# A change to a kernel

A Trainium2 kernel in raw Bass. Each change is traced through the code before it is run; then its result is given, and at the end why.

## The inputs

From the reference program:

~~~python
D_MODEL = 1024
BATCH = 1
SEQ = 1024
DEPTH = 1
DEC_BATCH = 8
DEC_SEQ = 1
PAST_LEN = 8192
PAGE_SIZE = 128
D_MIX = D_MODEL
D_HGRN = D_MIX // 2
D_S5 = D_MIX - D_HGRN
HGRN_HEAD_DIM = 128
HGRN_HEADS = D_HGRN // HGRN_HEAD_DIM
HGRN_CHUNK = 64
S5_GROUP_CH = 16
S5_GROUPS = D_S5 // S5_GROUP_CH
S5_STATE = 64
D_FF = ((8 * D_MODEL // 3 + 127) // 128) * 128
CONV_W = 3
D_IN_PROJ = 4 * D_HGRN + D_S5
ALPHA = (2 * DEPTH) ** 0.25
BETA = (8 * DEPTH) ** -0.25
LN_EPS = 1e-5
RMS_EPS = 1e-6
F_FLOOR = 1e-20
kernel_name = "hymba_hgrn2_s5_convffn_deepnorm_step"
~~~

The reference program's inputs, by name, type and shape:

~~~text
x_prompt: float32 [1, 1024, 1024]
x_sample: float32 [8, 1, 1024]
state_hgrn: float32 [1, 8, 4, 128, 128]
state_s5_re: float32 [1, 8, 32, 64]
state_s5_im: float32 [1, 8, 32, 64]
cache_ffn_conv: float32 [1, 8, 2, 5632]
w_in: float32 [1, 1024, 2560]
hgrn_lb_logits: float32 [1, 512]
hgrn_norm_g: float32 [1, 128]
s5_lambda_re: float32 [1, 32, 64]
s5_lambda_im: float32 [1, 32, 64]
s5_log_dt: float32 [1, 32]
s5_b_re: float32 [1, 32, 64, 16]
s5_b_im: float32 [1, 32, 64, 16]
s5_c_re: float32 [1, 32, 16, 64]
s5_c_im: float32 [1, 32, 16, 64]
s5_d: float32 [1, 512]
w_glu: float32 [1, 512, 512]
w_out: float32 [1, 1024, 1024]
ln1_g: float32 [1, 1024]
ln1_b: float32 [1, 1024]
w_ffn_up: float32 [1, 1024, 5632]
ffn_conv_w: float32 [1, 3, 5632]
ffn_conv_b: float32 [1, 5632]
w_ffn_down: float32 [1, 2816, 1024]
ln2_g: float32 [1, 1024]
ln2_b: float32 [1, 1024]
~~~

## The kernel

This version passes the check below. Parts that the changes do not touch are left out, as marked.

~~~python
import concourse.bass as bass
from concourse import mybir
from contextlib import ExitStack
F32 = mybir.dt.float32
F32R = mybir.dt.float32r
ALU = mybir.AluOpType
ACT = mybir.ActivationFunctionType
P = 128
D = 1024
KD = D // P
TP = 1024
NS = 8
T = TP + NS
NB = 3
CW = T // NB
HEADS = 4
CH = 128
NC = TP // CH
FF = 2816
JT = FF // P
G = 32
GC = G // HEADS
PR = GC // 2
SS = 64
L = 8
NL = TP // L
UC = NS + NL + NS
HC = NS + 1 + NL
ALPHA = 2.0 ** 0.25
LN_EPS = 1e-5
RMS_EPS = 1e-6
F_FLOOR = 1e-20
PARTS = [(0, 8), (8, 7), (15, 7)]
# ... lines 34 to 36 left out
INV_TWO_PI = 0.15915494309189535
ROUND = 12582912.0
PI_SAFE = 3.1415925
U_N, F_N, GLU_N, OUT_N, FFN_N = 0, 4, 16, 20, 28
Y_GROUPS = [(0, 2, 4), (6,), (1, 3, 5), (7,)]
LEVELS = [1, 2, 4, 8, 16, 32, 64]
def unit_of(kind, h):
    return F_N + 3 * h + kind
DIRECT = (14, 15)
def rows_of(n):
    if n < GLU_N:
        return list(range(KD))
    if n < OUT_N:
        return list(range(HEADS))
    return list(range(HEADS, KD)) + list(range(HEADS))
PART = 1.32
LO_BEGIN, LO_END = 11, OUT_N + 2
LO_AFTER = 2
SLOTS = [
    ("1", "1", "1", "1 load+", "1 s0 vb0", "sig+ 1 vb1", "1 a+", "1 b+"),
    ("1 kt", "1 kv", "1 o save 1", "ms0 1 load+ ms1", "s0 ms2 1 vb0", "vb1 sig+ fin 1", "1 a+ y", "1 b+ gelu0"),
    ("1 kt gelu1", "1 kv", "1 o save 1", "ms0 1 load+ ms1 gelu2", "s0 ms2 1 vb0 gelu3", "vb1 q3 sig+ fin 1", "1 a+", "1 b+ glu"),
    ("1 kt", "1 kv", "1 o save 1", "ms0 1 ms1", "s0 ms2 1 vb0", "vb1 fin 1", "1", "1 z mix0 mix1 mix2 out"),
]
TAIL = "kt 1 kv 2 o save 3 ms0 ms1 2 ms2 2 fin mix3 2"
def order():
    o, queue = [], []
    def unit(n, parts=None):
        last = len(rows_of(n)) - 1
        return [(1.32, [("part", n, i)] + ([("unit", n)] if i == last else []) +
                 ([("z", n - 1 - GLU_N)] if GLU_N < n < OUT_N and i == 1 else []))
                for i in (range(last + 1) if parts is None else parts)]
    def put(us):
        while us > 0 and queue:
            if (queue[0][1][-1] == ("unit", DIRECT[0]) and ("o", 1) not in o or
                    queue[0][1][-1] == ("unit", DIRECT[1]) and ("fin", 1) not in o):
                return
            t, steps = queue.pop(0)
            o.extend(steps)
            us -= t
    def before(*step):
        while queue and step not in o:
            put(0.1)
    def run(step, h):
# ... lines 81 to 89 left out
        elif step in ("a+", "b+"):
# ... lines 91 to 95 left out
        elif step in ("kt", "kv", "o", "fin"):
# ... lines 97 to 103 left out
        elif step == "y":
            before("part", DIRECT[1], HEADS - 1)
            o.extend([("y_load", 0), ("y_load", 1)])
        elif step[:4] == "gelu":
            c = int(step[4])
            o.append(("gelu", c))
            if c < 2:
                o.append(("y_load", c + 2))
        elif step == "glu":
            for n in range(GLU_N, OUT_N):
                queue.extend(unit(n))
        elif step == "z":
            before("unit", OUT_N - 1)
            o.extend([("z", HEADS - 1), ("mix_load", 0)])
        elif step[:3] == "mix":
            c = int(step[3])
            o.append(("mix", c))
            if c < 2:
                o.append(("mix_load", c + 1))
        elif step == "out":
            queue.extend(unit(OUT_N, range(KD - 1)) + unit(OUT_N + 1, range(KD - 1)))
        else:
            raise ValueError(step)
    queue += unit(0) + unit(1)
    o.append(("s5_param", 0))
    put(100)
    o.append(("wv", 0))
    queue += unit(2) + unit(3)
    later = [p for n in range(F_N, DIRECT[0]) for p in unit(n)]
# ... lines 133 to 159 left out
    for step in TAIL.split():
# ... lines 161 to 167 left out
def with_splits(o):
    out, due = [], []
    for s in o:
        out.append(s)
        if s[0] in ("part", "level", "values", "kt", "kv", "o"):
            due = [(n, left - 1) for n, left in due]
            while due and due[0][1] <= 0:
                out.append(("lo", due.pop(0)[0]))
        if s[0] == "unit" and LO_BEGIN <= s[1] + 2 < LO_END:
            due.append((s[1] + 2, LO_AFTER))
    assert not due
    return out
ORDER = order()
# ... lines 181 to 189 left out
        elif s[0] in ("vb", "ms"):
            names.append(s)
        elif s[0] in parts:
            names += [s + (x,) for x in parts[s[0]]]
    return {name: (i % 2, i // 2) for i, name in enumerate(names)}
USES = bank_uses()
class Lane:
    def __init__(self, eng, own):
        self.eng, self.own, self.count, self.last = eng, own, {}, None
    def __call__(self, ins, event=None, by=1):
        if isinstance(event, tuple):
            ins.then_inc(event[0], by)
            self.last = event
            return event
        sem = self.own if event is None else event
        ins.then_inc(sem, by)
        key = id(sem)
        self.count[key] = self.count.get(key, 0) + by
        self.last = (sem, self.count[key])
        return self.last
    def sync(self, token=None):
        token = token or self.last
        if token:
            self.eng.wait_ge(*token)
def layer(nc, xT, w_units, w_v, w_glu, w_out, w_up, w_dn, s5q, s5p, dskip, lbl, normg, lnp, convp, s0, cache_old,
          yT, hp, s5st, cache_new, hs, cache_row0):
    ctx = ExitStack()
    with ctx:
        def sb(name, shape, dt=F32, c=ctx):
            return c.enter_context(nc.sbuf_tensor(name, shape, dt))
        def sem(name):
            return ctx.enter_context(nc.semaphore(name))
        XH, XL = sb("XH", [P, KD, T], F32R), sb("XL", [P, KD, T], F32R)
# ... lines 223 to 231 left out
        psum = ctx.enter_context(nc.psum_tensor("psum", [P, 8, 512], F32))
# ... lines 233 to 235 left out
        st = [sb(f"st{i}", [P, GC * (NS + NL)], F32, ph1) for i in range(3)]
        pa = ExitStack()
        WVH, WVL = sb("WVH", [P, KD, 512], F32R, pa), sb("WVL", [P, KD, 512], F32R, pa)
        U = sb("U", [P, GC, UC], F32, pa)
        TM = sb("TM", [P, GC, P], F32, pa)
        BT = [sb(f"BT{i}", [P, PR, P], F32, pa) for i in range(2)]
        prm = [sb(f"prm{i}", [P, 320], F32, pa) for i in range(2)]
        lam = sb("lam", [P, 3, G // 2], F32, pa)
        CA = [sb(f"CA{i}", [P, PR, L + 1, 16], F32, pa) for i in range(2)]
        E = sb("E", [P, 2, PR, NL], F32, pa)
        PW = sb("PW", [P, 2, G // 2, L + 1], F32, pa)
# ... lines 247 to 249 left out
        KS = sb("KS", [16, GC, P], F32, pa)
# ... lines 251 to 256 left out
        WB = [H5[i][:, :, NS + 1:NS + 1 + NL] for i in range(2)]
        pa.close()
        pb = ExitStack()
        FZ, Q = [sb(f"FZ{i}", [P, T], F32, pb) for i in range(2)], [sb(f"Q{i}", [P, T], F32, pb) for i in range(2)]
        SG, K = [sb(f"SG{i}", [P, T], F32, pb) for i in range(2)], [sb(f"K{i}", [P, T], F32, pb) for i in range(2)]
        QP = [sb(f"QP{i}", [P, TP], F32, pb) for i in range(2)]
        DP = [sb(f"DP{i}", [P, TP], F32, pb) for i in range(2)]
        SC = [sb(f"SC{i}", [P, NC, CH], F32, pb) for i in range(2)]
        KTQ = sb("KTQ", [P, T], F32, pb)
        KT = KTQ[:, 0:TP].rearrange("p (c n) -> p c n", c=NC)
        S_all = sb("S_all", [P, NC + 1, P], F32, pb)
        S0 = sb("S0", [P, NS, P], F32, pb)
        O = sb("O", [P, T], F32, pb)
        sel = sb("sel", [NS, NS, P], F32, pb)
        gbuf = sb("gbuf", [P, T], F32, pb)
        gel = [st[1][:, 0:T], gbuf[:, :]]
        pb.close()
        ph1.close()
        R = sb("R", [P, KD, T])
# ... lines 276 to 281 left out
        AH, AL = sb("AH", [P, PARTS[0][1], T], F32R), sb("AL", [P, PARTS[0][1], T], F32R)
# ... lines 283 to 286 left out
        uscr = nc.dram_tensor("uscr", [HEADS, P, T], F32).ap()
        fscr = nc.dram_tensor("fscr", [3 * HEADS, P, T], F32).ap()
        yscr = nc.dram_tensor("yscr", [HEADS, P, GC * (NS + NL)], F32).ap()
        oscr = nc.dram_tensor("oscr", [HEADS, P, T], F32).ap()
        def sems(names):
            return (sem(x) for x in names.split())
        def two(name):
            return [sem(f"{name}{i}") for i in range(2)]
        loaded = two("loaded")
# ... lines 296 to 304 left out
        wv_hi, wv_lo, x_used = sems("wv_hi wv_lo x_used")
        st_out = [sem(f"st_out{i}") for i in range(3)]
        prm_in, (lam_in, u_in, t_in) = two("prm_in"), sems("lam_in u_in t_in")
        p_dt, p_e, p_ang, p_sin, wb_ready, ca_ready, k_ready = sems("p_dt p_e p_ang p_sin wb_ready ca_ready k_ready")
        h5_ready, ys_out, s5_full, s5_out = sems("h5_ready ys_out s5_full s5_out")
        fq_in, (sg_in, s0_in, hp_saved, hs_saved) = two("fq_in"), sems("sg_in s0_in hp_saved hs_saved")
        sig_done, sg_done, kf_ready, qp_ready, lv_ready = sems("sig_done sg_done kf_ready qp_ready lv_ready")
        sf_ready, sq_ready, rms_e, o_full, o_out = sems("sf_ready sq_ready rms_e o_full o_out")
        y_in, (g_ready, g_hi, g_lo) = two("y_in"), sems("g_ready g_hi g_lo")
        z_ready, z_hi, z_lo, oa_in, m_hi, m_lo = sems("z_ready z_hi z_lo oa_in m_hi m_lo")
        xt_in, (racc_ready, xc_ready, sq_done, sq_mm) = two("xt_in"), sems("racc_ready xc_ready sq_done sq_mm")
        mean_mm = sem("mean_mm")
        var_e, t_ready, x1_hi, y_out = sems("var_e t_ready x1_hi y_out")
        x1_lo = two("x1_lo")
        cp_in, cache_out = two("cp_in"), two("cache_out")
        halo, u_full, h0_ready, conv_done, silu_done = sems("halo u_full h0_ready conv_done silu_done")
        a_ready, a_hi, a_lo, row0_out = sems("a_ready a_hi a_lo row0_out")
        block = ctx.enter_context(nc.Block())
        def banks(slot):
            return psum[:, 3 * slot:3 * slot + 3, 0:CW]
# ... lines 325 to 327 left out
        def b3(ap):
            return ap.rearrange("p (b n) -> p b n", b=NB)
        def evacuated(n):
            return evac[n % 2], n // 2 + 1
        def filled(name):
            b, k = USES[name]
            return fill[b], k + 1
        def freed(name):
            b, k = USES[name]
            return free[b], k + 1
        def decay(h, m):
            if m == 1:
                return FZ[h % 2][:, 0:TP]
            return DP[h % 2][:, TP - 2 * TP // m:TP - TP // m]
        def static_source(n):
            if n < GLU_N:
                return w_units[n], KD * P
            if n < OUT_N:
                return w_glu[n - GLU_N], HEADS * P
            return w_out[n - OUT_N], KD * P
        def stored(i, n):
            return st_out[i], 16 * len([m for m in range(min(n, DIRECT[0])) if m % 3 == i])
        @block.sync
        def _(sp):
            def load_weights(n, slot, src, width):
                if not isinstance(n, int) or n >= 2:
                    sp.wait_ge(lo_done, n - 1)
                sp.dma_start(raw[slot][:, 0:width], src).then_inc(loaded[slot], 16)
            def load_x(k):
                if k >= 3:
                    sp.wait_ge(x_lo, k - 2)
                sp.dma_start(st[k % 3][:, 0:T], xT[k]).then_inc(x_in[k % 3], 16)
            def load_wv(k):
                s = k % 4
                if k >= 4:
                    sp.wait_ge(wv_lo, k - 3)
                sp.dma_start(wv_st[s], w_v[k]).then_inc(wv_in[s], 16)
            def store_unit(n):
                sp.wait_ge(*evacuated(n))
                dst = uscr[n] if n < F_N else fscr[n - F_N]
                sp.dma_start(dst, st[n % 3][:, 0:T]).then_inc(st_out[n % 3], 16)
            def load_u(c):
                sp.wait_ge(st_out[c % 3], 16 * (c // 3 + 1))
                if c == 0:
                    sp.wait_ge(consts, 1)
                else:
                    sp.wait_ge(*filled(("s5_y", c - 1, 3)))
                v = uscr[c].rearrange("(g j) n -> j g n", j=16)
                for s in range(L):
                    sp.dma_start(U[16 * s:16 * s + 16, :, NS:NS + NL], v[:, :, NL * (7 - s):NL * (8 - s)]).then_inc(u_in, 16)
                sp.dma_start(U[16 * 7:16 * 8, :, 0:NS], v[:, :, TP:T]).then_inc(u_in, 16)
                sp.dma_start(U[0:16, :, NS + NL:UC], v[:, :, TP:T]).then_inc(u_in, 16)
# ... lines 380 to 387 left out
            for src, dst in ((lbl, lbt[:, 0, :]), (normg, ng[:, :]), (lnp, ln_sb[:, :, :]), (dskip, dk[:, :])):
                sp.dma_start(dst, src).then_inc(small_in, 16)
            for c in range(2):
                sp.dma_start(prm[c][:, :], s5p[c]).then_inc(prm_in[c], 16)
# ... lines 392 to 397 left out
            for step in ORDER:
# ... lines 399 to 429 left out
                elif kind == "hp_load":
# ... lines 431 to 434 left out
                    for i, dst in enumerate((FZ, Q)):
                        n = unit_of(i, c)
                        if n not in DIRECT:
                            sp.wait_ge(*stored(n % 3, n + 1))
                            sp.dma_start(dst[c % 2][:, :], fscr[n - F_N]).then_inc(fq_in[c % 2], 16)
                    if c:
                        n = unit_of(2, c - 1)
# ... lines 442 to 445 left out
                elif kind == "s0_load":
# ... lines 447 to 449 left out
                    else:
                        sp.wait_ge(hs_saved, 16 * c)
                        sp.wait_ge(*filled(("o", c - 1, "s")))
                    sp.dma_start(S0[:, :, :], s0[:, c].rearrange("b d e -> d b e")).then_inc(s0_in, 16)
                elif kind == "save":
                    sp.wait_ge(*freed(("vb", c, 1)))
                    sp.dma_start(hs[:, c].rearrange("b d e -> d b e"), S0[:, :, :]).then_inc(hs_saved, 16)
                    sp.wait_ge(*freed(("kv", c, 1)))
                    sp.dma_start(hp[c], S_all[:, NC, :]).then_inc(hp_saved, 16)
                elif kind == "fin" and c < HEADS - 1:
                    sp.wait_ge(o_full, c + 1)
                    sp.dma_start(oscr[c], O[:, :]).then_inc(o_out, 16)
                elif kind == "y_load":
                    if c < 2:
                        sp.wait_ge(*stored((0, 2)[c], DIRECT[0]))
                    else:
                        sp.wait_ge(g_ready, c - 1)
                    v = yscr[c].rearrange("(t j) (g n) -> j g t n", j=16, g=GC)
                    for g in range(GC):
                        sp.dma_start(st[2 * (c % 2)][16 * g:16 * g + 16, :].rearrange("p (t n) -> p t n", t=L),
                                     v[:, g]).then_inc(y_in[c % 2], 16)
                elif kind == "mix_load":
                    sp.wait_ge(g_lo, HEADS)
                    sp.wait_ge(o_out, 16 * (c + 1))
                    if c >= 1:
                        sp.wait_ge(m_lo, c)
                    sp.dma_start(st[0][:, 0:T], oscr[c]).then_inc(oa_in, 16)
                elif kind == "mix" and c == HEADS - 1:
                    sp.wait_ge(m_lo, HEADS)
                    sp.wait_ge(hp_saved, 16 * HEADS)
                    sp.wait_ge(hs_saved, 16 * HEADS)
                    for m in range(2):
                        sp.dma_start(xt[m][:, :], xT[m]).then_inc(xt_in[m], 16)
            def conv_params(j0, i, s, first):
                if not first:
                    sp.wait_ge(conv_done, 2 * (j0 + i) + s - 1)
                sp.dma_start(cp[s][:, :], convp[bass.ds(2 * (j0 + i) + s, 1)].rearrange("a p n -> p (a n)")).then_inc(cp_in[s], 16)
            def store_cache(j):
                for s in range(2):
                    sp.wait_ge(u_full, 2 * j + s + 1)
                    sp.dma_start(cache_new[bass.ds(2 * j + s, 1)].rearrange("a p n -> p (a n)"), ub[s][:, TP:2 + T]).then_inc(cache_out[s], 16)
            n0 = FFN_N
            for j0, nk in PARTS:
                def pair(i, first=False):
                    for s in range(2):
                        load_weights(n0 + 2 * i + s, s, w_up[bass.ds(2 * (j0 + i) + s, 1)].rearrange("a p n -> p (a n)"), KD * P)
                        conv_params(j0, i, s, first)
                    if not first:
                        store_cache(j0 + i - 1)
# ... lines 499 to 523 left out
        def _(act):
            me = Lane(act, act_own)
            def exp_and_ln():
                act.preload_act_table_set("natural_log_exp_and_others")
            def split_hi(n, count, slot, width):
                act.wait_ge(loaded[slot], 16 * count)
                if not isinstance(n, int) or n >= 2:
                    act.wait_ge(mm_done, n - 1)
                me(act.activation(wh[slot][:, 0:width], raw[slot][:, 0:width], ACT.Copy), hi_done)
# ... lines 533 to 541 left out
            def use(name):
                b, k = USES[name]
                act.wait_ge(fill[b], k + 1)
                return psum[:, 6 + b, :], (free[b], k + 1)
            for step in ORDER:
                kind, c = step[0], step[1]
                if kind == "unit":
# ... lines 549 to 576 left out
                    elif c < OUT_N:
                        m = c - GLU_N
                        if m:
                            act.wait_ge(z_ready, m)
                        else:
                            act.wait_ge(g_lo, HEADS)
                        me(act.activation(b3(st[1][:, 0:T]), banks(s), ACT.Sigmoid), evacuated(c))
                        exp_and_ln()
                    split_hi(c + 2, h + 2, s, static_source(c + 2)[1] if c + 2 < FFN_N else KD * P)
                elif kind == "z":
                    act.wait_ge(z_ready, c + 1)
                    me(act.activation(XH[:, HEADS + c, :], st[2][:, 0:T], ACT.Copy), z_hi)
                elif kind == "values":
# ... lines 590 to 645 left out
                elif kind == "gelu":
                    act.wait_ge(y_in[c % 2], 16 * GC * (c // 2 + 1))
                    if c >= 2:
                        act.wait_ge(g_lo, c - 1)
                    elif c == 0:
                        act.wait_ge(x_used, 1)
                        act.wait_ge(*stored(1, DIRECT[0]))
                    src = st[2 * (c % 2)][:, :].rearrange("p (t n) -> p n t", t=L)
                    out = gel[c % 2]
                    me(act.activation(out[:, 0:TP].rearrange("p (n t) -> p n t", t=L), src[:, NS:NS + NL, :], ACT.Gelu))
                    me(act.activation(out[:, TP:T], src[:, 0:NS, 0], ACT.Gelu), g_ready)
                    exp_and_ln()
                    me.sync()
                    me(act.activation(XH[:, c, :], out, ACT.Copy), g_hi)
                elif kind == "mix":
                    if c < HEADS - 1:
                        act.wait_ge(oa_in, 16 * (c + 1))
                    else:
                        act.wait_ge(o_full, HEADS)
                    act.wait_ge(mm_done, OUT_N)
                    me(act.activation(XH[:, c, :], st[0][:, 0:T] if c < HEADS - 1 else O[:, :], ACT.Copy), m_hi)
                elif kind == "wv":
                    for k in range(KD):
                        act.wait_ge(wv_in[k % 4], 16 * (k // 4 + 1))
                        me(act.activation(WVH[:, k, :], wv_st[k % 4], ACT.Copy), wv_hi)
                elif kind == "s5_param":
                    act.wait_ge(lam_in, 16)
                    me(act.activation(sm[:, 0, :], lam[:, 2, :], ACT.Exp), p_dt)
                    act.wait_ge(p_e, 1)
                    me(act.activation(sm[:, 2, :], sm[:, 1, :], ACT.Exp))
# ... lines 676 to 678 left out
            def layer_norm(w):
                exp_and_ln()
                for m in range(KD):
                    act.wait_ge(xc_ready, KD * w + m + 1)
                    if KD * w + m >= 2:
                        act.wait_ge(sq_mm, KD * w + m - 1)
                    me(act.activation(sq[m % 2][:, :], R[:, m, :], ACT.Square), sq_done)
                act.wait_ge(sq_mm, KD * (w + 1))
                me(act.activation(b3(rstd[:, :]), banks(1), ACT.Ln, bias=eps_ln[:, :]))
                me.sync()
                me(act.activation(rstd[:, :], rstd[:, :], ACT.Exp, scale=-0.5), var_e)
# ... lines 690 to 699 left out
            for q, (j0, nk) in enumerate(PARTS):
                def pair(i, first=False, last=False):
                    for s in range(2):
# ... lines 703 to 713 left out
                        act.wait_ge(cp_in[s], 16 * (j0 + i + 1))
                        act.activation(b3(ub[s][:, 2:2 + T]), banks(s), ACT.Copy).then_inc(u_full, 1)
                        act.activation(b3(hb[s][:, :]), banks(s), ACT.Identity, scale=cp[s][:, 2:3], bias=cp[s][:, 3:4]).then_inc(evac[s], 1)
                        if not last:
                            act.wait_ge(loaded[s], 16 * (n0 // 2 + i + 2))
                            act.activation(wh[s][:, :], raw[s][:, :], ACT.Copy).then_inc(hi_done, 1)
                        else:
                            act.wait_ge(loaded[s], 16 * (n0 // 2 + i + 2))
                            act.activation(wh[s][:, 0:nk * P], raw[s][:, 0:nk * P], ACT.Copy).then_inc(hi_done, 1)
                    act.wait_ge(conv_done, 2 * (j0 + i) + 2)
                    act.activation(hb[1][:, :], hb[1][:, :], ACT.Silu).then_inc(silu_done, 1)
                    act.wait_ge(a_ready, j0 + i + 1)
                    act.activation(AH[:, bass.ds(i, 1), :].rearrange("p a n -> p (a n)"), hb[0][:, :], ACT.Copy).then_inc(a_hi, 1)
                a = 0
                if j0 == 0:
# ... lines 729 to 734 left out
                with act.Fori(0, KD // 2 - 1) as i:
                    for s in range(2):
                        act.wait_ge(loaded[s], 16 * (n0 // 2 + i + 2))
                        act.wait_ge(mm_done, n0 + 2 * i + s + 1)
                        act.activation(wh[s][:, 0:nk * P], raw[s][:, 0:nk * P], ACT.Copy).then_inc(hi_done, 1)
                n0 += KD
                if q + 1 < len(PARTS):
                    for s in range(2):
                        act.wait_ge(loaded[s], 16 * (n0 // 2 + 1))
                        act.wait_ge(mm_done, n0 + s - 1)
                        act.activation(wh[s][:, :], raw[s][:, :], ACT.Copy).then_inc(hi_done, 1)
            layer_norm(1)
            for m in range(KD):
# ... lines 748 to 750 left out
        def _(pool):
            me = Lane(pool, pool_own)
            def split_lo(n, slot, width):
                pool.wait_ge(hi_done, n + 1)
                me(pool.tensor_tensor(wl[slot][:, 0:width], raw[slot][:, 0:width], wh[slot][:, 0:width].bitcast(F32), ALU.subtract), lo_done)
            def split(dst, src, hi):
                return pool.tensor_tensor(dst, src, hi.bitcast(F32), ALU.subtract)
            split_lo(0, 0, KD * P)
# ... lines 759 to 773 left out
                me(pool.memset(v, 1.0))
                me.sync()
                me(pool.affine_select(out=v, in_=v, compare_op=ALU.is_ge, fill=0.0, base=0,
                                      pattern=[[-2 * hh, P // (2 * hh)], [0, hh]], channel_multiplier=1))
                me.sync()
                me(pool.affine_select(out=v, in_=v, compare_op=ALU.is_ge, fill=0.0, base=hh - 1,
                                      pattern=[[2 * hh, P // (2 * hh)], [0, hh]], channel_multiplier=-1))
            for step in ORDER:
                kind, c = step[0], step[1]
                if kind == "z":
                    pool.wait_ge(z_hi, c + 1)
                    me(split(XL[:, HEADS + c, :], st[2][:, 0:T], XH[:, HEADS + c, :]), z_lo)
                elif kind == "unit" and not LO_BEGIN <= c + 2 < LO_END:
                    m = c - OUT_N
                    if 1 <= m < KD - 1:
                        pool.wait_ge(*evacuated(OUT_N))
                        pool.wait_ge(*evacuated(c))
                        if m > 1:
                            me.sync(summed)
                        summed = me(pool.tensor_tensor(racc[:, :], R[:, 0, :] if m == 1 else racc[:, :], R[:, m, :], ALU.add),
                                    racc_ready if m == KD - 2 else None)
                    if c + 2 == LO_END:
                        pool.wait_ge(lo_done, LO_END)
                    split_lo(c + 2, c % 2, static_source(c + 2)[1] if c + 2 < FFN_N else KD * P)
                elif kind == "wv":
# ... lines 799 to 802 left out
                    pool.wait_ge(ys_out, 16 * HEADS)
                    pool.wait_ge(s5_out, 16 * HEADS)
                    me(pool.memset(sel[:, :, :], 0.0))
                    me(pool.memset(SC[0][:, :, :], 0.0))
                    me(pool.memset(SC[1][:, :, :], 0.0))
                    me(pool.memset(S_all[:, 0, :], 0.0))
                    me.sync()
                    me(pool.affine_select(out=sel[:, :, :], in_=sel[:, :, :], compare_op=ALU.not_equal, fill=1.0, base=0,
                                          pattern=[[-1, NS], [0, P]], channel_multiplier=1), consts)
                elif kind == "gelu":
                    pool.wait_ge(g_hi, c + 1)
                    me(split(XL[:, c, :], gel[c % 2], XH[:, c, :]), g_lo)
                elif kind == "mix":
                    pool.wait_ge(m_hi, c + 1)
                    me(split(XL[:, c, :], st[0][:, 0:T] if c < HEADS - 1 else O[:, :], XH[:, c, :]), m_lo)
            for m in range(1, KD, 2):
                pool.wait_ge(x1_hi, m + 1)
                me(split(XL[:, m, :], R[:, m, :], XH[:, m, :]), x1_lo[1])
            n0 = FFN_N
            for q, (j0, nk) in enumerate(PARTS):
                def pair(i, width):
                    for s in range(2):
                        pool.wait_ge(hi_done, n0 + 2 * i + s + 3)
                        pool.tensor_tensor(wl[s][:, 0:width], raw[s][:, 0:width], wh[s][:, 0:width].bitcast(F32), ALU.subtract).then_inc(lo_done, 1)
                    pool.wait_ge(a_hi, j0 + i + 1)
                    a = bass.ds(i, 1)
                    pool.tensor_tensor(AL[:, a, :].rearrange("p a n -> p (a n)"), hb[0][:, :],
                                       AH[:, a, :].rearrange("p a n -> p (a n)").bitcast(F32), ALU.subtract).then_inc(a_lo, 1)
                with pool.Fori(0, nk - 1) as i:
                    pair(i, KD * P)
                pair(nk - 1, nk * P)
                n0 += 2 * nk
                if q + 1 < len(PARTS):
                    with pool.Fori(0, KD // 2 - 1) as i:
                        for s in range(2):
                            pool.wait_ge(hi_done, n0 + 2 * i + s + 3)
                            pool.tensor_tensor(wl[s][:, 0:nk * P], raw[s][:, 0:nk * P], wh[s][:, 0:nk * P].bitcast(F32), ALU.subtract).then_inc(lo_done, 1)
                else:
                    for m in range(KD):
# ... lines 842 to 851 left out
                if q + 1 < len(PARTS):
                    for s in range(2):
                        pool.wait_ge(hi_done, n0 + s + 1)
                        pool.tensor_tensor(wl[s][:, :], raw[s][:, :], wh[s][:, :].bitcast(F32), ALU.subtract).then_inc(lo_done, 1)
        @block.tensor
        def _(pe):
            def products(slot, k, xh, xl, first, last):
                w_h, w_l = wh[slot][:, k * P:(k + 1) * P], wl[slot][:, k * P:(k + 1) * P]
                for p_, (w, x) in enumerate(((w_h, xh), (w_h, xl), (w_l, xh))):
                    for b in range(NB):
                        ins = nc.tensor.matmul(psum[:, 3 * slot + b, 0:CW], w, x[:, k, CW * b:CW * b + CW],
                                               start=(first and p_ == 0), stop=(last and p_ == 2))
                return ins
            def unit(n, slot, nk, xh, xl, ready=None):
                pe.wait_ge(lo_done, n + 1)
                if not isinstance(n, int) or n >= 2:
                    pe.wait_ge(evac[slot], (n0_half(n)))
                for k in range(nk):
                    if ready:
                        ready(k)
                    last = products(slot, k, xh, xl, k == 0, k == nk - 1)
                last.then_inc(mm_done, 1)
            half = {}
            def n0_half(n):
                return half["v"] if half.get("v") is not None else n // 2
            class Use:
                def __init__(self, name):
                    self.b, k = USES[name]
                    if k:
                        pe.wait_ge(free[self.b], k)
                    self.ps = psum[:, 6 + self.b, :]
                def done(self, ins):
                    ins.then_inc(fill[self.b], 1)
            pe.wait_ge(x_lo, 1)
            for step in ORDER:
                kind, c = step[0], step[1]
                if kind == "part":
# ... lines 889 to 896 left out
                    elif c == GLU_N:
                        pe.wait_ge(g_lo, HEADS)
                    elif c >= OUT_N and k >= HEADS:
                        pe.wait_ge(z_lo, HEADS)
                    elif c >= OUT_N:
                        pe.wait_ge(m_lo, k + 1)
                    last = products(s, k, XH, XL, i == 0, i == len(rows) - 1)
                    if i == len(rows) - 1:
# ... lines 905 to 991 left out
                elif kind == "kv":
                    for b in range(2):
                        pe.wait_ge(*freed(("kt", c, b)))
                        u = Use((kind, c, b))
                        for i in range(4):
# ... lines 997 to 1007 left out
                elif kind == "o":
                    pe.wait_ge(*freed(("level", c, len(LEVELS), 0)))
                    for b in range(2):
                        pe.wait_ge(*freed(("kv", c, b)))
                        u = Use((kind, c, b))
                        for i in range(4):
# ... lines 1014 to 1046 left out
                def pair(i):
                    for s in range(2):
                        half["v"] = n0 // 2 + i
                        unit(n0 + 2 * i + s, s, KD, XH, XL)
                def staggered(parts, nk, xh, xl, ready):
                    for s, k in parts:
                        if k == 0:
                            pe.wait_ge(lo_done, n0 + s + 1)
                            pe.wait_ge(evac[s], n0 // 2)
                        pe.wait_ge(*ready(k))
                        last = products(s, k, xh, xl, k == 0, k == nk - 1)
                        if k == nk - 1:
                            last.then_inc(mm_done, 1)
# ... lines 1060 to 1068 left out
                def down(i):
                    for s in range(2):
                        half["v"] = n0 // 2 + i
                        unit(n0 + 2 * i + s, s, nk, AH, AL)
# ... lines 1073 to 1080 left out
        def _(dve):
            me = Lane(dve, dve_own)
            TT, TS, STT = dve.tensor_tensor, dve.tensor_scalar, dve.scalar_tensor_tensor
            def use(name):
                b, k = USES[name]
                dve.wait_ge(fill[b], k + 1)
                return psum[:, 6 + b, :], (free[b], k + 1)
# ... lines 1088 to 1091 left out
            def do(ins, event=None):
                me(ins, event)
                me.sync()
            def S(i):
                return sm[:, i, :]
            def powers(A, top):
                m, n = 1, A.shape[2]
                while m < top:
                    w = min(m, top - m)
                    src = A[:, :, :, 1:1 + w]
                    f = [A[:, i, :, m:m + 1].unsqueeze(1).to_broadcast([P, 2, n, w]) for i in range(2)]
                    u_ = [x[:, 0:2 * n * w].rearrange("p (i r n) -> p i r n", i=2, r=n) for x in (ta5, tb5)]
                    me(TT(u_[0], src, f[0], ALU.mult))
                    do(TT(u_[1], src, f[1], ALU.mult))
                    me(TT(A[:, 0, :, m + 1:m + 1 + w], u_[0][:, 0], u_[1][:, 1], ALU.subtract))
                    do(TT(A[:, 1, :, m + 1:m + 1 + w], u_[0][:, 1], u_[1][:, 0], ALU.add))
                    m *= 2
# ... lines 1109 to 1278 left out
            def hp_a(h, stage):
                f = FZ[h % 2]
                if stage == 0:
                    dve.wait_ge(sig_done, h + 1)
                    me(TS(K[h % 2][:, :], K[h % 2][:, :], oml[:, h:h + 1], None, ALU.mult), kf_ready)
                    me(TS(f[:, :], f[:, :], oml[:, h:h + 1], lb[:, h:h + 1], ALU.mult, ALU.add))
                    me.sync()
                    return
                me(TS(f[:, :], f[:, :], F_FLOOR, None, ALU.max))
                me.sync()
                me(TT(QP[h % 2][:, :], f[:, 0:TP], Q[h % 2][:, 0:TP], ALU.mult), qp_ready)
            def double(h, m):
                d = decay(h, m).rearrange("p (n two) -> p n two", two=2)
                me(TT(decay(h, 2 * m), d[:, :, 0], d[:, :, 1], ALU.mult))
                me.sync()
            def halves(ap, hh):
                v = ap[:, 0:TP].rearrange("p (b two x) -> p b two x", two=2, x=hh)
                return v[:, :, 0, :], v[:, :, 1, :]
            def extend(h, hh):
                d = decay(h, hh).rearrange("p (n two) -> p n two", two=2)
                d0, d1 = (d[:, :, i:i + 1].to_broadcast([P, TP // (2 * hh), hh]) for i in range(2))
                k0, q1 = halves(K[h % 2], hh)[0], halves(QP[h % 2], hh)[1]
                me(TT(k0, k0, d1, ALU.mult))
                me(TT(q1, q1, d0, ALU.mult), lv_ready)
            def level(h, l):
# ... lines 1304 to 1318 left out
                me.sync()
            def kv(h):
                if h:
                    dve.wait_ge(hp_saved, 16 * h)
                for b in range(2):
                    ps, fr = use(("kv", h, b))
                    for i in range(4):
                        k = 4 * b + i
                        me.sync()
                        me(STT(S_all[:, k + 1, :], S_all[:, k, :], decay(h, CH)[:, k:k + 1], ps[:, i * P:(i + 1) * P], ALU.mult, ALU.add),
                           fr if i == 3 else None)
                me.sync()
            def vb(h, b):
                if b == 0:
                    dve.wait_ge(sf_ready, h + 1)
                ps, fr = use(("vb", h, b))
                for i in range(4):
                    k = 4 * b + i
                    me(STT(S0[:, k, :], ps[:, i * P:(i + 1) * P], K[h % 2][:, TP + k:TP + k + 1], S0[:, k, :], ALU.mult, ALU.add),
                       fr if i == 3 else None)
            def fin(h):
                dve.wait_ge(rms_e, h + 1)
                me(TT(O[:, :], O[:, :], KTQ[:, :], ALU.mult))
                me.sync()
                if h < HEADS - 1:
                    dve.wait_ge(sg_done, h + 1)
                else:
                    dve.wait_ge(*evacuated(DIRECT[1]))
                me(STT(O[:, :], O[:, :], ng[:, :], SG[h % 2][:, :], ALU.mult, ALU.mult), o_full)
            first_level = True
            for step in ORDER:
                kind, c = step[0], step[1]
                if kind == "lo":
                    dve.wait_ge(hi_done, c + 1)
                    if c == LO_BEGIN:
                        dve.wait_ge(lo_done, LO_BEGIN)
                    w = static_source(c)[1]
                    me(TT(wl[c % 2][:, 0:w], raw[c % 2][:, 0:w], wh[c % 2][:, 0:w].bitcast(F32), ALU.subtract), lo_done)
                elif kind == "s5_param":
# ... lines 1358 to 1369 left out
                elif kind == "level":
                    if first_level:
                        dve.wait_ge(consts, 2)
                        first_level = False
                    level(c, step[2])
                elif kind == "kv":
                    kv(c)
                elif kind == "vb":
                    vb(c, step[2])
                elif kind == "fin":
                    fin(c)
                elif kind == "z":
                    m = c
                    dve.wait_ge(*evacuated(GLU_N + m))
                    if m:
                        dve.wait_ge(z_lo, m)
                    me(TT(st[2][:, 0:T], XH[:, m, :].bitcast(F32), XL[:, m, :].bitcast(F32), ALU.add))
                    me.sync()
                    me(TT(st[2][:, 0:T], st[2][:, 0:T], st[1][:, 0:T], ALU.mult), z_ready)
                elif kind == "unit" and c >= OUT_N:
                    m = c - OUT_N
                    dve.wait_ge(mm_done, c + 1)
                    dve.wait_ge(xt_in[m % 2], 16 * (m // 2 + 1))
                    if m == 0:
                        dve.wait_ge(o_out, 16 * (HEADS - 1))
                        dve.wait_ge(hp_saved, 16 * HEADS)
                        dve.wait_ge(hs_saved, 16 * HEADS)
                        dve.wait_ge(m_lo, HEADS)
                    me(STT(b3(R[:, m, :]), b3(xt[m % 2][:, :]), ALPHA, banks(c % 2), ALU.mult, ALU.add), evacuated(c))
            def layer_norm(w):
                dve.wait_ge(mean_mm, w + 1)
                for m in range(KD):
                    me(TT(b3(R[:, m, :]), b3(R[:, m, :]), banks(0), ALU.subtract), xc_ready)
                dve.wait_ge(var_e, w + 1)
                def low(m):
                    dve.wait_ge(x1_hi, m + 1)
                    me(TT(XL[:, m, :], R[:, m, :], XH[:, m, :].bitcast(F32), ALU.subtract), x1_lo[0])
                for m in range(KD):
                    me(TT(R[:, m, :], R[:, m, :], rstd[:, :], ALU.mult), t_ready)
                    if w == 0 and m % 2:
                        low(m - 1)
# ... lines 1411 to 1434 left out
                def down(i):
                    for s in range(2):
                        m = bass.ds(2 * i + s, 1)
                        n = n0 + 2 * i + s
                        dve.wait_ge(mm_done, n + 1)
                        r = R[:, m, :].rearrange("p a n -> p (a n)")
                        if q == 0:
                            STT(b3(r), b3(r), ALPHA, banks(s), ALU.mult, ALU.add).then_inc(evac[s], 1)
                        else:
                            TT(b3(r), b3(r), banks(s), ALU.add).then_inc(evac[s], 1)
# ... lines 1445 to 1450 left out
_OUTS = [((KD, P, T), "yT"), ((HEADS, P, P), "hp"), ((HEADS, P, 2, PR, NS + 1), "s5st"),
         ((2 * JT, P, 2 + NS), "cache_new"), ((NS, HEADS, P, P), "hs"), ((NS, 2 * FF), "cache_row0")]
def _layout(x_prompt, x_sample, state_hgrn, state_s5_re, state_s5_im, cache_ffn_conv, w_in, hgrn_lb_logits, hgrn_norm_g,
            s5_lambda_re, s5_lambda_im, s5_log_dt, s5_b_re, s5_b_im, s5_c_re, s5_c_im, s5_d, w_glu, w_out, ln1_g, ln1_b,
            w_ffn_up, ffn_conv_w, ffn_conv_b, w_ffn_down, ln2_g, ln2_b):
    import numpy as np
    def tiles(w, kt, nt):
        return w.reshape(kt, P, nt, P).transpose(2, 1, 0, 3).reshape(nt, P, kt * P)
    x = np.concatenate([x_prompt[0], x_sample[:, 0]], axis=0)
# ... lines 1460 to 1462 left out
    def per_group(a):
        a = a.reshape((HEADS, PR, 2, SS) + a.shape[2:])
        return np.moveaxis(a, 1, 3).reshape((HEADS, P, -1))
# ... lines 1466 to 1482 left out
def kernel(**inputs):
# ... lines 1484 to 1488 left out
    args = [nc.dram_tensor(f"in_{k}", a.shape, F32, kind="ExternalInput").ap() for k, a in arrays.items()]
    args += [nc.dram_tensor(f"out_{k}", shape, F32, kind="ExternalOutput").ap() for shape, k in _OUTS]
# ... lines 1491 to 1503 left out
~~~

## The check

Each version is built for the chip and then run in the instruction-level simulator with its race detector on. The run must end, and the outputs must be finite and agree with the reference within bounds. A version can fail by a data race, a semaphore race, a deadlock, NaN or inf, wrong values, a read of memory that it has not written, or a refusal by the build. The simulator fills memory that was never written with NaN and refuses most reads of bytes that still belong to an earlier tile.

## Change 1, to the kernel above

~~~diff
--- before.py
+++ after.py
@@ -53,12 +53,12 @@
 LO_BEGIN, LO_END = 11, OUT_N + 2
 LO_AFTER = 2
 SLOTS = [
-    ("1", "1", "1", "1 load+", "1 s0 vb0", "sig+ 1 vb1", "1 a+", "1 b+"),
-    ("1 kt", "1 kv", "1 o save 1", "ms0 1 load+ ms1", "s0 ms2 1 vb0", "vb1 sig+ fin 1", "1 a+ y", "1 b+ gelu0"),
-    ("1 kt gelu1", "1 kv", "1 o save 1", "ms0 1 load+ ms1 gelu2", "s0 ms2 1 vb0 gelu3", "vb1 q3 sig+ fin 1", "1 a+", "1 b+ glu"),
-    ("1 kt", "1 kv", "1 o save 1", "ms0 1 ms1", "s0 ms2 1 vb0", "vb1 fin 1", "1", "1 z mix0 mix1 mix2 out"),
+    ("1 1", "2", "2", "2 load+ 1", "2 s0 vb0", "sig+ 2 vb1", "2 a+ 1", "2 b+"),
+    ("2 kt", "1 kv 1", "1 o save 1", "1 ms0 1 load+ ms1", "1 s0 ms2 1 vb0", "1 vb1 sig+ fin 1", "1 a+ 1 y", "2 b+ gelu0"),
+    ("1 kt gelu1", "1 kv gl0", "1 o save gl1 gelu2", "ms0 1 load+ ms1 gelu3", "s0 gl2 ms2 1 vb0 q3", "vb1 gl3 glu sig+ fin 2", "2 a+ mld0 mld1", "2 b+"),
+    ("2 kt", "2 kv", "2 o save", "2 ms0 1 ms1", "1 s0 ms2 1 vb0", "vb1 fin z 1 zl mix0", "ml0 mix1 1 out ml1 mix2", "2 ml2"),
 ]
-TAIL = "kt 1 kv 2 o save 3 ms0 ms1 2 ms2 2 fin mix3 2"
+TAIL = "kt 1 kv 2 o save 3 ms0 1 ms1 2 ms2 2 fin 1 mix3 2 ml3"
 def order():
     o, queue = [], []
     def unit(n, parts=None):
@@ -114,12 +114,18 @@
                 queue.extend(unit(n))
         elif step == "z":
             before("unit", OUT_N - 1)
-            o.extend([("z", HEADS - 1), ("mix_load", 0)])
+            o.append(("z", HEADS - 1))
+        elif step == "zl":
+            o.append(("zl", HEADS - 1))
+        elif step[:3] == "mld":
+            o.append(("mix_load", int(step[3])))
         elif step[:3] == "mix":
             c = int(step[3])
             o.append(("mix", c))
-            if c < 2:
-                o.append(("mix_load", c + 1))
+            if c == 0:
+                o.append(("mix_load", 2))
+        elif step[:2] in ("gl", "ml"):
+            o.append((step[:2], int(step[2])))
         elif step == "out":
             queue.extend(unit(OUT_N, range(KD - 1)) + unit(OUT_N + 1, range(KD - 1)))
         else:
@@ -311,7 +317,8 @@
         sig_done, sg_done, kf_ready, qp_ready, lv_ready = sems("sig_done sg_done kf_ready qp_ready lv_ready")
         sf_ready, sq_ready, rms_e, o_full, o_out = sems("sf_ready sq_ready rms_e o_full o_out")
         y_in, (g_ready, g_hi, g_lo) = two("y_in"), sems("g_ready g_hi g_lo")
-        z_ready, z_hi, z_lo, oa_in, m_hi, m_lo = sems("z_ready z_hi z_lo oa_in m_hi m_lo")
+        z_ready, z_hi, z_lo, m_hi, m_lo = sems("z_ready z_hi z_lo m_hi m_lo")
+        oa_in = two("oa_in")
         xt_in, (racc_ready, xc_ready, sq_done, sq_mm) = two("xt_in"), sems("racc_ready xc_ready sq_done sq_mm")
         mean_mm = sem("mean_mm")
         var_e, t_ready, x1_hi, y_out = sems("var_e t_ready x1_hi y_out")
@@ -339,6 +346,8 @@
             if m == 1:
                 return FZ[h % 2][:, 0:TP]
             return DP[h % 2][:, TP - 2 * TP // m:TP - TP // m]
+        def mixed(c):
+            return O[:, :] if c == HEADS - 1 else gbuf[:, :] if c % 2 else st[0][:, 0:T]
         def static_source(n):
             if n < GLU_N:
                 return w_units[n], KD * P
@@ -471,9 +480,9 @@
                 elif kind == "mix_load":
                     sp.wait_ge(g_lo, HEADS)
                     sp.wait_ge(o_out, 16 * (c + 1))
-                    if c >= 1:
-                        sp.wait_ge(m_lo, c)
-                    sp.dma_start(st[0][:, 0:T], oscr[c]).then_inc(oa_in, 16)
+                    if c >= 2:
+                        sp.wait_ge(m_lo, c - 1)
+                    sp.dma_start(mixed(c), oscr[c]).then_inc(oa_in[c % 2], 16)
                 elif kind == "mix" and c == HEADS - 1:
                     sp.wait_ge(m_lo, HEADS)
                     sp.wait_ge(hp_saved, 16 * HEADS)
@@ -659,11 +668,11 @@
                     me(act.activation(XH[:, c, :], out, ACT.Copy), g_hi)
                 elif kind == "mix":
                     if c < HEADS - 1:
-                        act.wait_ge(oa_in, 16 * (c + 1))
+                        act.wait_ge(oa_in[c % 2], 16 * (c // 2 + 1))
                     else:
                         act.wait_ge(o_full, HEADS)
                     act.wait_ge(mm_done, OUT_N)
-                    me(act.activation(XH[:, c, :], st[0][:, 0:T] if c < HEADS - 1 else O[:, :], ACT.Copy), m_hi)
+                    me(act.activation(XH[:, c, :], mixed(c), ACT.Copy), m_hi)
                 elif kind == "wv":
                     for k in range(KD):
                         act.wait_ge(wv_in[k % 4], 16 * (k // 4 + 1))
@@ -780,10 +789,7 @@
                                       pattern=[[2 * hh, P // (2 * hh)], [0, hh]], channel_multiplier=-1))
             for step in ORDER:
                 kind, c = step[0], step[1]
-                if kind == "z":
-                    pool.wait_ge(z_hi, c + 1)
-                    me(split(XL[:, HEADS + c, :], st[2][:, 0:T], XH[:, HEADS + c, :]), z_lo)
-                elif kind == "unit" and not LO_BEGIN <= c + 2 < LO_END:
+                if kind == "unit" and not LO_BEGIN <= c + 2 < LO_END:
                     m = c - OUT_N
                     if 1 <= m < KD - 1:
                         pool.wait_ge(*evacuated(OUT_N))
@@ -809,12 +815,6 @@
                     me.sync()
                     me(pool.affine_select(out=sel[:, :, :], in_=sel[:, :, :], compare_op=ALU.not_equal, fill=1.0, base=0,
                                           pattern=[[-1, NS], [0, P]], channel_multiplier=1), consts)
-                elif kind == "gelu":
-                    pool.wait_ge(g_hi, c + 1)
-                    me(split(XL[:, c, :], gel[c % 2], XH[:, c, :]), g_lo)
-                elif kind == "mix":
-                    pool.wait_ge(m_hi, c + 1)
-                    me(split(XL[:, c, :], st[0][:, 0:T] if c < HEADS - 1 else O[:, :], XH[:, c, :]), m_lo)
             for m in range(1, KD, 2):
                 pool.wait_ge(x1_hi, m + 1)
                 me(split(XL[:, m, :], R[:, m, :], XH[:, m, :]), x1_lo[1])
@@ -1345,6 +1345,11 @@
                 else:
                     dve.wait_ge(*evacuated(DIRECT[1]))
                 me(STT(O[:, :], O[:, :], ng[:, :], SG[h % 2][:, :], ALU.mult, ALU.mult), o_full)
+            def split(dst, src, hi):
+                return TT(dst, src, hi.bitcast(F32), ALU.subtract)
+            def z_split(m):
+                dve.wait_ge(z_hi, m + 1)
+                me(split(XL[:, HEADS + m, :], st[2][:, 0:T], XH[:, HEADS + m, :]), z_lo)
             first_level = True
             for step in ORDER:
                 kind, c = step[0], step[1]
@@ -1378,11 +1383,20 @@
                     vb(c, step[2])
                 elif kind == "fin":
                     fin(c)
+                elif kind == "gl":
+                    dve.wait_ge(g_hi, c + 1)
+                    me(split(XL[:, c, :], gel[c % 2], XH[:, c, :]), g_lo)
+                elif kind == "ml":
+                    dve.wait_ge(m_hi, c + 1)
+                    me(split(XL[:, c, :], mixed(c), XH[:, c, :]), m_lo)
+                elif kind == "zl":
+                    z_split(c)
                 elif kind == "z":
                     m = c
+                    if m:
+                        z_split(m - 1)
                     dve.wait_ge(*evacuated(GLU_N + m))
-                    if m:
-                        dve.wait_ge(z_lo, m)
+                    me.sync()
                     me(TT(st[2][:, 0:T], XH[:, m, :].bitcast(F32), XL[:, m, :].bitcast(F32), ALU.add))
                     me.sync()
                     me(TT(st[2][:, 0:T], st[2][:, 0:T], st[1][:, 0:T], ALU.mult), z_ready)
~~~

### Trace

1. The hunks in order.
 - SLOTS and TAIL: the amounts of projection work per slot change. Tokens `gl0..3`, `ml0..3`, `zl`, `mld0`, `mld1` appear; `glu`, `z`, `q3`, `gelu2`, `gelu3`, `mix*` and `out` move.
 - `order()`: `zl`, `mld`, `gl` and `ml` are parsed; `z` no longer emits a load, and `mix` 0 emits `mix_load` 2.
 - Semaphores: `oa_in` becomes a pair.
 - `mixed(c)`: st[0] for 0 and 2, gbuf for 1, O for 3.
 - SP: `mix_load` destination, guard and semaphore. ACT: `mix` wait and source.
 - Pool loses the z, gelu and mix splits. DVE gains `gl`, `ml`, `zl`, `z_split`, and a sync in `z`.

2. Parsing. `glu` is matched before `step[:2] in ("gl","ml")`, and `gelu` by four characters. `mld0` meets `step[:3] == "mld"` before the two-character test, and `mix0` does not begin with `ml`. `zl` has its own arm. The earlier arms are partly left out; the printed ones send every new token to the intended kind.

3. Gelu chain. ACT `gelu` 0 writes gel[0]=st[1], then XH[0], and g_hi reaches 1. DVE `gl` 0 waits g_hi 1, writes XL[0], g_lo 1. ACT `gelu` 2 reuses st[1] behind `act.wait_ge(g_lo, c - 1)` = 1; `gelu` 3 reuses gbuf behind g_lo 2. ORDER has gelu0, gelu1, gl0, gl1, gelu2, gelu3, gl2, gl3, so each wait's source is earlier in ORDER. `y_load` 2 and 3 still wait g_ready 1 and 2. XL[0..3] was read by PE until x_used, which ACT waits before gelu 0; `gl` inherits that through g_hi.

4. Could PE block on g_lo with `gl3` behind it? `glu` queues units 16..19 after `gl3` in its slot. PE waits g_lo 4 at unit 16, and ACT's sigmoid into st[1] waits the same, so gl2 has finished reading st[1]. `glu` now precedes `fin` of head 1 in that slot, but units 14 and 15 are held by the guards in `put`. Where their parts enter the queue is left out; appending `glu` at the tail keeps them in front if they are already there, as `y`'s call to `before` suggests.

5. z chain. z 0: `evacuated(16)`, then the add reads XH[0], XL[0]. XL[0] now comes from DVE itself. Is `me.sync()` enough if DVE's last instruction was a `lo`? `Lane` counts only DVE's increments of lo_done, while Pool made the first 11, so that token can be too small. The order holds anyway: evacuated(16) follows ACT's wait for g_lo 4, which every gl increments. z 1: `z_split(0)` waits z_hi 1, reads st[2], writes XL[4], z_lo 1. Only DVE increments z_lo now, so the sync on it is exact before st[2] is rewritten. ACT's read of st[2] ended with z_hi 1. Trips 2 and 3 repeat. `zl` supplies z_lo 4, which PE needs for rows 4..7 of unit 20.

6. XL[4..7] as a write target: earlier readers are units up to 15 and the `values` steps. DVE reaches z_split only after evacuation of unit 16, whose mm_done follows them on PE. TensorE's in-order matmul completion (the Trainium skill, PSUM page) closes this.

7. mix loads. `mld0`, `mld1` stand in row 2 slot 6, after `fin` of head 1. SP waits g_lo 4 and o_out 16 or 32. Who still reads st[0] and gbuf? st[0] was read by gelu 2, gbuf by gelu 3's copy and gl3; all precede g_lo 4. Load 0 goes to oa_in[0] (16), load 1 to oa_in[1] (16), load 2 to oa_in[0] (32). ACT waits `16 * (c // 2 + 1)`: 16, 16, 32. Could loads 0 and 2 share oa_in[0] in flight? Load 2 waits m_lo 1, which follows m_hi 1, which follows oa_in[0] at 16, so load 0 is complete. The DMA page's warning about a semaphore with two transfers in flight does not bite.

8. Does SP stall for ever at `mix_load` 2? It waits m_lo 1 (`ml0`, next slot) and o_out 48 (fin 2, earlier). ml0 needs ACT mix0, which needs oa_in[0] at 16 and mm_done 20; `before("unit", 19)` under `z` placed all GLU units earlier. DVE work up to ml0 needs only loads issued earlier in ORDER. The stall ends.

9. Overwriting XH[c] and XL[c] in mix. PE's GLU reads end at mm_done 20. DVE's z reads end before z_ready 4, which ACT waits at z 3, ahead of mix0. `ml` on DVE is behind m_hi. This closes both rows.

10. Does PE reach a row of unit 20 too early and stall the tail? Rows run 4,5,6,7,0,1,2,3, each part costing 1.32. After `out`: "2 ml2" emits rows 4,5; "kt 1" row 6; "kv 2" rows 7,0; "3" emits rows 1, 2 and part (21,0). Row 0 needs m_lo 1, row 1 m_lo 2, row 2 m_lo 3; ml0, ml1 and ml2 are all before. Then 1+2+2+1 puts emit six parts, (21,1)..(21,6), row 2 included. Seven parts of each unit are queued, so the queue is empty before `mix3 2 ml3`. The last parts need m_lo 4; their place is in left-out lines after the TAIL loop starts, presumably after ml3.

11. SP at `mix` 3 waits m_lo 4, made by `ml3` later in ORDER. ml3 needs only m_hi 4, and ACT's mix 3 needs o_full 4 from fin, already past. No load lies between, so no cycle.

12. Space aliasing. R, xt and racc are allocated after `ph1.close()`, R over st. xt loads wait m_lo 4, DVE's R write waits m_lo 4, and Pool's racc write waits `evacuated(OUT_N)`, after that. The new gbuf reads by mix1 and ml1 are inside m_lo 2. Pool's lost waits (z_hi, g_hi, m_hi) guarded only the removed splits; its later XL rows wait x1_hi.

13. `lo` placement. Unit 18 schedules lo 20, two counted steps on, inside unit 19; unit 19 schedules lo 21, which falls by the following levels or first parts of unit 20, before part (21,0). `assert not due` holds with those parts following. More `lo` steps may land beside DVE functions whose inner syncs are partly left out; of the printed ones, `double`, `kv` and `hp_a` 0 sync at their end, so there a weak lo token hides nothing visible.

14. Operands. The DVE subtract writes F32R from F32 in SBUF, the same form as `low`; all start at partition 0, one quadrant, so the VectorE hang condition is absent. One more semaphore is small. `q3` moves before vb1 of head 2, which uses K[0] and S0; its own body is left out, and `o` of head 1 already precedes it.

15. Weighing: no fault met. The riskiest new access is the load of oscr[1] into gbuf, closed by `sp.wait_ge(g_lo, HEADS)`; next is row 2 of unit 20 against ml2, closed by the count in step 10. Remaining doubt lies in left-out parts of `order`. The forecast is a pass.

Verdict before the run: it passes the check (chance of passing: 82 in 100).

### Result

The version passed the check.

## Why change 1 passed

A near version deadlocked:

~~~text
DeadlockException: Deadlock detected!
simulate(): machine quiescent with 45 timeline(s) still parked — deadlock:
  core 0 I-1069: parked on SemWait { wait: SyncWait { sync_type: semaphore, id: 100, ant_name: Some("loaded0"), wait_mode: sem_ge_imm, wait_value: Some(160), wait_reg: None }, receive_overhead_ns: 4 }
  core 0 I-1734: parked on SemWait { wait: SyncWait { sync_type: semaphore, id: 103, ant_name: Some("lo_done"), wait_mode: sem_ge_imm, wait_value: Some(22), wait_reg: None }, receive_overhead_ns: 8 }
[cut]
~~~

From that version to this one:

~~~diff
--- before.py
+++ after.py
@@ -56,5 +56,5 @@
     ("1 1", "2", "2", "2 load+ 1", "2 s0 vb0", "sig+ 2 vb1", "2 a+ 1", "2 b+"),
     ("2 kt", "1 kv 1", "1 o save 1", "1 ms0 1 load+ ms1", "1 s0 ms2 1 vb0", "1 vb1 sig+ fin 1", "1 a+ 1 y", "2 b+ gelu0"),
-    ("1 kt gelu1", "1 kv gl0", "1 o save gl1 gelu2", "ms0 1 load+ ms1 gelu3", "s0 gl2 ms2 1 vb0 q3", "vb1 gl3 glu sig+ fin 2", "2 a+", "2 b+"),
+    ("1 kt gelu1", "1 kv gl0", "1 o save gl1 gelu2", "ms0 1 load+ ms1 gelu3", "s0 gl2 ms2 1 vb0 q3", "vb1 gl3 glu sig+ fin 2", "2 a+ mld0 mld1", "2 b+"),
     ("2 kt", "2 kv", "2 o save", "2 ms0 1 ms1", "1 s0 ms2 1 vb0", "vb1 fin z 1 zl mix0", "ml0 mix1 1 out ml1 mix2", "2 ml2"),
 ]
@@ -111,5 +111,4 @@
                 o.append(("y_load", c + 2))
         elif step == "glu":
-            o.extend([("mix_load", 0), ("mix_load", 1)])
             for n in range(GLU_N, OUT_N):
                 queue.extend(unit(n))
@@ -119,4 +118,6 @@
         elif step == "zl":
             o.append(("zl", HEADS - 1))
+        elif step[:3] == "mld":
+            o.append(("mix_load", int(step[3])))
         elif step[:3] == "mix":
             c = int(step[3])
~~~

The most fragile new ordering is on SP. `mix_load` 1 waits `sp.wait_ge(o_out, 16 * (c + 1))`, which is 32, and the second 16 comes only from SP's own DMA at `fin` 1, `sp.dma_start(oscr[c], O[:, :]).then_inc(o_out, 16)`. Code order decides it: that `fin` must precede the load in ORDER. The version has `vb1 gl3 glu sig+ fin 2` and then `2 a+ mld0 mld1`, so both stores, heads 0 and 1, are issued before SP waits.

The near version emitted both loads inside `glu`, ahead of that slot's `fin`. Only head 0's store had been issued, so o_out could reach 16 and SP waited for 32 on an increment behind its own wait. The later SP weight loads then never issued. The printed `loaded0` wait for 160, the tenth slot-0 load (unit 18), is likely ACT's `split_hi`. The `lo_done` wait for 22 fits Pool's `LO_END` wait, which Pool can reach early because it skips the units whose low parts DVE makes; PE cannot be at unit 21 while unit 18's weights are not loaded. SP's own entry is not in the printed part of the message, so the o_out wait is read from the code.

Load 2 has the same form and holds: fin 2 precedes mix0, and m_lo 1 comes from `ml0`, whose inputs precede it.

On a chip. No chip run of this version is shown, and a pass in the simulator leaves that open.

The trace in hindsight. The forecast was right. Step 7 decided it: it placed `mld0`, `mld1` "after `fin` of head 1" and named the waits o_out 16 or 32. It did not say that SP itself makes those increments, so that an earlier place would hang; step 8 did the full stall test only for load 2, and step 15 ranked the g_lo guard on gbuf as riskiest instead. Steps 4, 10 ("presumably after ml3"), 13 and 14 rested partly on left-out lines of `order` or other bodies. The run settles for the simulator that these doubts caused no deadlock, race or wrong value.

To carry over. When a load is moved within an in-order issuing stream, check whether the semaphore it waits on is raised by a DMA the same stream issues, and count how many of those come before the new place.
